# A change to a kernel

A Trainium2 kernel in raw Bass. Each change is traced through the code before it is run; then its result is given, and at the end why.

## The inputs

From the reference program:

~~~python
D_MODEL = 1024
BATCH = 1
SEQ = 512
DEPTH = 1
HEAD_DIM = 128
MIX_WIDTH = D_MODEL
GDN_WIDTH = MIX_WIDTH // 2
RET_WIDTH = MIX_WIDTH - GDN_WIDTH
GDN_HEADS = GDN_WIDTH // HEAD_DIM
RET_HEADS = RET_WIDTH // HEAD_DIM
SHORT_CONV = 4
FFN_CONV = 3
D_FF = ((8 * D_MODEL // 3 + 255) // 256) * 256
CHUNK = 64
RET_ROPE_BASE = 10000.0
EPS = 1e-6
IN_SPLITS = (GDN_WIDTH, GDN_WIDTH, GDN_WIDTH, GDN_WIDTH, GDN_HEADS, GDN_HEADS,
             RET_WIDTH, RET_WIDTH, RET_WIDTH, RET_WIDTH)
IN_COLS = 4 * GDN_WIDTH + 2 * GDN_HEADS + 4 * RET_WIDTH
DEPTH_2 = 2
HEAD_DIM_2 = 64
Q_HEADS = 8
KV_HEADS = 2
GROUP = Q_HEADS // KV_HEADS
ATTN_WIDTH = Q_HEADS * HEAD_DIM_2
KV_WIDTH = KV_HEADS * HEAD_DIM_2
WINDOW = 128
BLOCK = 128
POOL_WIDTH = D_MODEL - ATTN_WIDTH
POOL_WINDOWS = (2, 4, 8, 16)
POOL_GROUPS = len(POOL_WINDOWS)
POOL_GC = POOL_WIDTH // POOL_GROUPS
EVEN_IN = ATTN_WIDTH + 2 * KV_WIDTH + ATTN_WIDTH + POOL_WIDTH + POOL_WIDTH
CONV_WIDTH = D_MODEL
CONV_K = 31
def setup_inputs(seed=0):
    out = dict(first_inputs(seed))
    for name, value in second_inputs(seed + 1).items():
        if name != "x":
            out[name + "_2"] = value
    return out
def setup_inputs(seed=0):
    import zlib
    import numpy as np
    out = dict(_drawn_inputs(seed))
    spreads = {}
    factors = {'gdn_norm_w': 4.504, 'mlp_norm_w': 2.939, 'a_sinks_2': 3.802, 'c_ln_b_2': 4.766}
    for name, (base, spread) in spreads.items():
        noise = np.random.default_rng([zlib.crc32(name.encode()), seed]).standard_normal(out[name].shape)
        drawn = base * np.exp(spread * noise) if base else spread * noise
        out[name] = __import__('jax').numpy.asarray(drawn.astype(out[name].dtype))
    for name, factor in factors.items():
        out[name] = (out[name] * factor).astype(out[name].dtype)
    return out
~~~

## The kernel

This version passes the check below. Parts that the changes do not touch are left out, as marked.

~~~python
import math
from contextlib import ExitStack
import numpy as np
import concourse.bass as bass
from concourse import mybir
P = 128
S = 512
D = 1024
KT = D // P
NB = S // P
H = 4
GW = H * P
# ... lines 13 to 16 left out
LN_EXP_SET = 6
# ... lines 18 to 28 left out
MUL, ADD, SUB = ALU.mult, ALU.add, ALU.subtract
# ... lines 30 to 37 left out
U1, U2, U3, U4, U5, U6, U7, U8 = 0, 32, 40, 84, 108, 126, 134, 158
UNITS = 166
M1, M2, M3, M4, M5, M6, M7, M8 = 0, 32, 40, 84, 92, 110, 118, 142
PAIRS = UNITS // 2
FILL = {1: 0, 2: 1, 3: 2, 5: 3, 6: 4, 7: 5, 8: 6}
PE_TAPS = [4, 5, 5, 5, 5, 5, 6, 6]
REST_BANK = [4, 5, 7, 6]
# ... lines 45 to 50 stand in the diff
        if 0 <= n - 2 * q < 8:
            return q + (n - 2 * q) % 4, (n - 2 * q) // 4
    return n // 2, n % 2
def halves_when_done(u):
# ... lines 55 to 63 left out
def split_when_free(p):
    return 4 * p - 2 if 2 * (p - 2) in QUADS else 4 * (p - 1)
def loads_before(p):
    n = 0
# ... lines 68 to 75 stand in the diff
        base = (nc.sbuf_base + 31) // 32 * 32
        def at(name, shape, dt, off):
            return nc.alloc_sbuf_tensor_at(name, shape, dt, offset=base + off)
        def sem(name):
            return ctx.enter_context(nc.semaphore(name))
# ... lines 81 to 85 left out
        G = 204800
        IDENT = at("ident", [P, P], F32, G)
        ONES = at("ones", [P, P], F32, G + 512)
        RSTD = at("rstd", [P, S], F32, G + 1024)
        ACC = at("acc", [P, S], F32, G + 3072)
# ... lines 91 to 95 left out
        CB = at("const_bias", [P, 4], F32, G + 7232)
# ... lines 97 to 100 left out
        XTOK = at("x_tok", [P, NB, D], F32, AR + 32768)
# ... lines 102 to 138 left out
        BETA = SM[:, 3, :]
# ... lines 140 to 170 left out
        AS = at("att_small", [P, 8, 8], F32, A3 + 82368)
# ... lines 172 to 177 left out
        CV = at("conv", [P, KT, S], F32, A3 + 17344)
        GT3 = at("gate3", [P, KT, S], F32, A3 + 57344)
        DG = at("tap_diag", [P, sum(PE_TAPS), P], F32, AR + 16384)
        ABUF = at("a_buf", [P, 4, S], F32, A3 + 41920)
        CT = at("c_t", [P, 2, S], F32, A3 + 50112)
        REST = at("x_by_token", [P, NB, D], F32, A3)
        YTOK = at("y_by_token", [P, NB, D], F32, A3 + 57344)
# ... lines 185 to 190 stand in the diff
        bank_free = sem("bank_free")
        op_src, op_hi, op_lo = sem("op_src"), sem("op_hi"), sem("op_lo")
        sq_ready, acc_done = sem("sq_ready"), sem("acc_done")
        stat_filled, rstd_ready = sem("stat_filled"), sem("rstd_ready")
# ... lines 195 to 228 left out
        pt_filled, pt_ready = sem("pt_filled"), sem("pt_ready")
        ov_filled, ov_taken = sem("att_o_filled"), sem("att_o_taken")
        pool_ready, py_filled, py_taken = sem("pooled_ready"), sem("pool_y_filled"), sem("pool_y_taken")
        ff_prod, ff_hi, ff_lo = sem("ff_product"), sem("ff_hi"), sem("ff_lo")
# ... lines 233 to 241 stand in the diff
        rest_filled, rest_taken, ot_ready = sem("x_t_filled"), sem("x_t_taken"), sem("out_ready")
        block = ctx.enter_context(nc.Block())
        def f32(ap):
            return ap.bitcast(F32)
# ... lines 246 to 249 left out
        def _(sp):
# ... lines 251 to 326 left out
            with sp.Fori(0, 2) as i:
                for j in range(6):
                    sp.wait_ge(w_lo, i * 24 + 4 * (U4 // 2 + j - 1))
                    g = j % 3
                    pair(0, j % 2, w_down, i * 512 + 256 * (j // 3), r0=g * D, n=8 if g < 2 else 6)
# ... lines 332 to 361 left out
            for p in range(U7 // 2, U7 // 2 + 8):
# ... lines 363 to 368 left out
                if j == 2:
                    sp.wait_ge(op_src, 40)
                    sp.dma_start(WPOST[:, :], a["post_norm_2"][1:2, :].broadcast_to([P, D])) \
                        .then_inc(wpost_in, 16)
            for p in range(U7 // 2 + 8, U8 // 2):
                free_slot(p)
                pair(p, p % 2, w7, 2 * D + (p - U7 // 2 - 8) * 256)
            w8 = a["c_w_out_2"][0]
            for p in range(U8 // 2, PAIRS):
                free_slot(p)
                j = p - U8 // 2
# ... lines 380 to 406 left out
        def _(gp):
            def split_lo(n, later=0):
                gp.wait_ge(w_hi, later + n + 1)
                nc.gpsimd.tensor_tensor(ring_half(WL, n), raw_half(n), f32(ring_half(WH, n)), SUB) \
# ... lines 411 to 417 left out
            nc.gpsimd.memset(ONES[:, :], 1.0).then_inc(ones_ready, 1)
            nc.gpsimd.memset(CB[:, 0:1], EPS).then_inc(ones_ready, 1)
            nc.gpsimd.memset(CB[:, 1:2], math.log(P ** -0.5)).then_inc(ones_ready, 1)
            nc.gpsimd.memset(CB[:, 2:3], 1.0).then_inc(ones_ready, 1)
# ... lines 422 to 424 left out
            gp.wait_ge(gb_ready, 1)
            gp.wait_ge(c2_in, 96)
# ... lines 427 to 430 left out
            gp.wait_ge(dexp, 1)
# ... lines 432 to 434 left out
            gp.wait_ge(m_ready, 1)
# ... lines 436 to 439 left out
            for level in range(5):
                unit(19 + level)
                for c in range(NB):
                    gp.wait_ge(txp_filled, 4 * level + c + 1)
# ... lines 444 to 446 left out
            with gp.Fori(0, 11) as i:
                for j in range(8):
                    split_lo(2 * U3 + j, i * 8)
            def add_squares(st, k0, k1):
                if k0 == 0:
                    gp.wait_ge(rstd_ready, st)
                for k in range(k0, k1):
                    gp.wait_ge(sq_ready, 8 * st + k + 1)
                    if k == 0:
                        nc.gpsimd.tensor_copy(ACC[:, :], SQ3[:, 0, :]).then_inc(acc_done, 1)
                    else:
                        gp.wait_ge(acc_done, 8 * st + k)
                        nc.gpsimd.tensor_tensor(ACC[:, :], ACC[:, :], SQ3[:, k % 2, :], ADD) \
                            .then_inc(acc_done, 1)
            for u in range(U4, UNITS):
                for q, st in ((U5, 3), (U7, 5)):
                    if u == q + 1:
                        add_squares(st, 0, SPLIT_AT[0])
                    if u == q + 2:
                        add_squares(st, SPLIT_AT[1], SPLIT_AT[2])
                split_lo(2 * u)
                for q, st in ((U5, 3), (U7, 5)):
                    if u == q + 1:
                        add_squares(st, SPLIT_AT[0], SPLIT_AT[1])
                    if u == q + 2:
                        add_squares(st, SPLIT_AT[2], KT)
                n = u - 2 - U7
                if 0 <= n < 24:
                    if n == 0:
                        gp.wait_ge(rstd_ready, 6)
                    gp.wait_ge(bank_free, M7 + n + 1)
# ... lines 478 to 483 stand in the diff
                        gp.wait_ge(half_done, 2 * U7)
                        gp.wait_ge(par_ready, 4)
                    n0, n1 = sum(PE_TAPS[:k]), sum(PE_TAPS[:k + 1])
                    nc.gpsimd.tensor_tensor(DG[:, n0:n1, :],
# ... lines 488 to 491 left out
        def _(act):
            steps = [0]
            def table(n):
                nc.scalar.add_instruction(mybir.InstLoadActFuncSet(
                    name=nc.get_next_instruction_name(), act_func_set_id=n,
                    engine=mybir.EngineType.Activation, ins=[], outs=[]))
            def step(ins):
                steps[0] += 1
                ins.then_inc(achain, 1)
                act.wait_ge(achain, steps[0])
            def split_hi(n, i=None):
# ... lines 503 to 512 left out
                nc.scalar.activation(ring_half(WH, n), raw_half(n), ACT.Copy).then_inc(w_hi, 1)
            def splits(u):
                if u not in QUADS:
                    split_hi(2 * u + 3)
                if u not in QUADS and u + 1 not in QUADS:
                    split_hi(2 * u + 4)
            def operand_hi(src, dst, scale):
# ... lines 520 to 538 stand in the diff
            for k in range(KT):
                act.wait_ge(op_src, k + 1)
                operand_hi(XT[:, k, :], XA[:, k, 0, :], vec("attn_norm_w", k))
                square(0, k, XT[:, k, :], SC[:, 2 + k % 2, :])
                if k % 2 == 1 and k < 7:
# ... lines 544 to 548 left out
            def values(c):
                act.wait_ge(tok_filled, 2 * c + 2)
                for h in range(H):
                    nc.scalar.activation(VB[:, h, :], PS[:, 5, h * P:(h + 1) * P], ACT.Copy,
                                         scale=BETA[:, 4 * c + h:4 * c + h + 1]).then_inc(tokv_ready, 1)
            def new_values(c):
                act.wait_ge(u_filled, c + 1)
                nc.scalar.activation(UU[:, :, :], PS[:, 7, :].rearrange("p (h v) -> p h v", h=H), ACT.Copy) \
                    .then_inc(u_ready, 1)
            def outputs(c):
                act.wait_ge(so_filled, 2 * c + 1)
                nc.scalar.activation(KQ[:, :, 1, c * P:(c + 1) * P],
                                     PS[:, 6, :].rearrange("p (h i) -> p h i", h=H), ACT.Copy) \
                    .then_inc(o_ready, 1)
            def weights_t(c):
                act.wait_ge(nw_filled, c)
                nc.scalar.activation(NW[:, :, :], PS[:, 6, :].rearrange("p (h c) -> p h c", h=H), ACT.Copy) \
                    .then_inc(nw_ready, 1)
            def ret_out(h):
                act.wait_ge(ro_filled, h + 1)
                nc.scalar.activation(RV[:, h, :, :].rearrange("p b i -> p (b i)"), PS[:, 6, :], ACT.Copy) \
                    .then_inc(ro_ready, 1)
            def ret_norm(r):
                table(LN_EXP_SET)
                act.wait_ge(rssq_filled, r + 1)
                rr = RR[:, 2 * r:2 * r + 2, :]
                step(nc.scalar.activation(rr, MX[:, 0:2, :], ACT.Ln, bias=CB[:, 0:1], scale=1.0 / P))
                nc.scalar.activation(rr, rr, ACT.Exp, scale=-0.5).then_inc(rr_ready, 1)
# ... lines 577 to 579 left out
            for u in range(U1, U2):
                splits(u)
                if u == 0:
                    stat(0)
                if 1 <= u <= 12:
                    tile_silu(u - 1)
                if u == 12:
                    act.wait_ge(silu_done, 8)
                    nc.scalar.activation(SQ4[:, :, :], KQ[:, :, 0, :], ACT.Square).then_inc(sqk, 1)
                    table(LN_EXP_SET)
                    act.wait_ge(sp_in, 1)
                    step(nc.scalar.activation(SPM, SPM, ACT.Exp))
                    step(nc.scalar.activation(SPM, SPM, ACT.Ln, bias=CB[:, 2:3]))
                    step(nc.scalar.activation(ALD[:, 0:4], ALD[:, 0:4], ACT.Exp))
                    nc.scalar.activation(SPB, SPB, ACT.Exp, scale=-1.0).then_inc(sp_done, 1)
                    act.wait_ge(ssq_filled, 1)
                    step(nc.scalar.activation(R4[:, :, :], MX, ACT.Ln, bias=CB[:, 0:1]))
                    nc.scalar.activation(R4[:, :, :], R4[:, :, :], ACT.Exp, scale=-0.5).then_inc(r4_ready, 1)
                    nc.scalar.activation(SQ4[:, :, :], KQ[:, :, 1, :], ACT.Square).then_inc(sqk, 1)
                if u == 13:
                    act.wait_ge(ssq_filled, 2)
                    act.wait_ge(kq_normed, 1)
                    step(nc.scalar.activation(R4[:, :, :], MX, ACT.Ln, bias=CB[:, 0:1]))
                    nc.scalar.activation(R4[:, :, :], R4[:, :, :], ACT.Exp, scale=-0.5, bias=CB[:, 1:2]) \
                        .then_inc(r4_ready, 1)
                if u == 14:
                    act.wait_ge(gc_ready, 1)
                    nc.scalar.activation(EGC, GC, ACT.Exp).then_inc(eb_ready, 1)
                    act.wait_ge(gcb_filled, 1)
                    nc.scalar.activation(EB[:, :, :].rearrange("p a i -> p (a i)"),
                                         MX.rearrange("p b s -> p (b s)"), ACT.Exp).then_inc(eb_ready, 1)
                    act.wait_ge(dmm_ready, 1)
                    nc.scalar.activation(T[:, :, :], T[:, :, :], ACT.Exp).then_inc(dexp, 1)
                    act.wait_ge(dmm_ready, 2)
                    nc.scalar.activation(M[:, :, :], M[:, :, :], ACT.Exp, scale=-1.0).then_inc(dexp, 1)
                if u == 17:
                    act.wait_ge(tt_filled, 1)
                    nc.scalar.activation(TT[:, :, :].rearrange("p a i -> p (a i)"),
                                         MX.rearrange("p b s -> p (b s)"), ACT.Copy).then_inc(tt_ready, 1)
# ... lines 619 to 622 left out
                if u == 25:
                    act.wait_ge(ro_ready, 4)
                    nc.scalar.activation(RR[:, :, :], RV[:, :, :, :].rearrange("p h b i -> p h (b i)"),
                                         ACT.Square).then_inc(rsq_ready, 1)
# ... lines 627 to 646 left out
                if u == 31:
# ... lines 648 to 657 left out
                    nc.scalar.activation(RR[:, :, :], KQ[:, :, 1, :], ACT.Square).then_inc(rsq_ready, 1)
# ... lines 659 to 665 left out
            nc.scalar.activation(RR[:, :, :], RR[:, :, :], ACT.Exp, scale=-0.5).then_inc(rr_ready, 1)
# ... lines 667 to 682 left out
            with act.Fori(0, 11) as i:
                for j in range(4):
# ... lines 685 to 689 left out
                    else:
                        act.wait_ge(ff_prod, i * 2 + j - 1)
                        nc.scalar.activation(ACTS[:, bass.ds(i * 2 + (j - 2), 1), 0, :]
                                             .rearrange("p a s -> p (a s)"), PRODF[:, j - 2, :], ACT.Copy) \
                            .then_inc(ff_hi, 1)
            for u in range(U4, U5 + 1):
                if u > U4 and (u - U4) % 6 == 0:
                    for k in (2 * ((u - U4) // 6) - 2, 2 * ((u - U4) // 6) - 1):
                        act.wait_ge(bank_free, M4 + k + 1)
                        square(2, k, RES[:, k, :], SQ4B[:, k % 2, :])
                if u < U5:
                    splits(u)
            stat(2)
            for k in range(KT):
# ... lines 704 to 707 left out
                square(3, k, RES[:, k, :], SQ3[:, k % 2, :])
            def probs(j):
                act.wait_ge(sc_ready, j + 1)
                lo = P if j < 2 else 0
                for t in range(4):
                    nc.scalar.activation(SB[:, j % 2, t, lo:256], SB[:, j % 2, t, lo:256], ACT.Exp,
                                         bias=AS[:, 1, t:t + 1], accum_out=AS[:, 2, t:t + 1]) \
                        .then_inc(p_exp, 1)
                nc.scalar.activation(AS[:, 3, 0:4], AS[:, 3, 0:4], ACT.Exp).then_inc(p_exp, 1)
            for u in range(U5, U6):
                splits(u)
                if u == U5:
                    stat(3)
                j = u - (U5 + 6)
                if j == 0:
                    act.wait_ge(vt_filled, 1)
                    nc.scalar.activation(VS[:, :, :], PS[:, 7, :].rearrange("p (b d) -> p b d", b=NB),
                                         ACT.Copy).then_inc(vt_ready, 1)
                if 1 <= j <= 8:
                    act.wait_ge(pt_filled, j)
                    lo = 1 if j - 1 < 2 else 0
                    nc.scalar.activation(PTS[:, :, lo:2, :],
                                         PS[:, 6:8, :].rearrange("p b (t w i) -> p (b t) w i", t=2, w=2)
                                         [:, :, lo:2, :], ACT.Copy).then_inc(pt_ready, 1)
                if 0 <= j < 8:
                    probs(j)
                if 1 <= j <= 8:
                    b, kv = (j - 1) // 2, (j - 1) % 2
                    act.wait_ge(ov_filled, j)
                    nc.scalar.activation(MIXF[kv * HD2:(kv + 1) * HD2, 0:4, b * P:(b + 1) * P],
                                         PS[kv * HD2:(kv + 1) * HD2, 6, :]
                                         .rearrange("p (t i) -> p t i", t=4), ACT.Copy).then_inc(ov_taken, 1)
                if j == 9:
                    act.wait_ge(py_filled, 1)
                    for g in range(4):
                        nc.scalar.activation(PL[:, g, :], MX[:, g, :], ACT.Copy,
                                             scale=vec("pool_scale", g)).then_inc(py_taken, 1)
# ... lines 745 to 762 left out
            for u in range(U6, U7):
                splits(u)
                k = u - U6
                if k >= 1:
                    act.wait_ge(bank_free, M6 + k)
                    square(4, k - 1, Y[:, k - 1, :], SQ3[:, (k - 1) % 2, :])
            act.wait_ge(bank_free, M6 + KT)
            square(4, KT - 1, Y[:, KT - 1, :], SQ3[:, 1, :])
            stat(4)
            for k in range(KT):
# ... lines 773 to 776 left out
                square(5, k, RES[:, k, :], SQ3[:, k % 2, :])
            stat(5)
            def activate(n):
# ... lines 780 to 782 left out
                if n < 16:
                    t = ABUF[:, n % 4, :]
# ... lines 785 to 787 left out
            for u in range(U7, U8):
# ... lines 789 to 791 left out
                    activate(n - 1)
                if 4 <= n < 16:
                    act.wait_ge(glu_ready, n // 2 - 1)
                act.wait_ge(half_done, halves_when_done(u))
                nc.scalar.activation(ABUF[:, n % 4, :] if n < 16 else GT3[:, n - 16, :],
# ... lines 797 to 806 stand in the diff
                    nc.scalar.activation(CV[:, k, :], CV[:, k, :], ACT.Silu, bias=vec("ln_b", k)) \
                        .then_inc(ln_done, 1)
                if k >= 1:
                    act.wait_ge(op_src, 40 + k)
                    operand_hi(CV[:, k - 1, :], XB[:, k - 1, 0, :], 1.0)
                if k >= 3:
                    split_hi(2 * U8 + k + 1)
            def x_by_token(k):
                act.wait_ge(rest_filled, k + 1)
                nc.scalar.activation(REST[:, :, k * P:(k + 1) * P],
                                     PS[:, REST_BANK[k % 4], :].rearrange("p (b f) -> p b f", b=NB),
                                     ACT.Copy).then_inc(rest_taken, 1)
            def squares_by_token(g):
                for b in range(NB):
                    if b < NB - 1:
                        act.wait_ge(y_done, 3 * g + b + 1)
                    else:
                        act.wait_ge(half_done, 2 * U8 + 8 * (g + 1))
                    if 4 * g + b >= 2:
                        act.wait_ge(ysq_done, 4 * g + b - 1)
                    nc.scalar.activation(CT[:, b % 2, :], PS[:, (M8 + b) % 4, :], ACT.Square,
                                         accum_out=AS[:, 0, 4 * g + b:4 * g + b + 1]).then_inc(ysq_done, 1)
            for k in range(4):
                x_by_token(k)
                if k % 2 == 1:
                    split_hi(2 * U8 + 10 + k // 2)
            squares_by_token(0)
            for k in range(4):
                split_hi(2 * U8 + 12 + k)
# ... lines 836 to 838 left out
            nc.scalar.activation(AS[:, 2, 0:4], AS[:, 1, 0:4], ACT.Sqrt, bias=CB[:, 0:1], scale=1.0 / D) \
                .then_inc(ysd_ready, 1)
        @block.vector
        def _(dve):
# ... lines 843 to 845 left out
            def step(ins):
                steps[0] += 1
                ins.then_inc(dchain, 1)
                dve.wait_ge(dchain, steps[0] if late[0] is None else late[0] + steps[0])
            def tile_done(u):
                dve.wait_ge(half_done, halves_when_done(u))
            def operand_lo(f, src, dst_lo, dst_hi, scale=1.0):
                dve.wait_ge(op_hi, f + 1)
# ... lines 854 to 861 stand in the diff
                    dve.wait_ge(acc_done, n)
                    v.tensor_tensor(ACC[:, :], ACC[:, :], sq, ADD).then_inc(acc_done, 1)
            MX16 = MX.rearrange("p b (h i) -> p (b h) i", h=H)
            def lastdim(ap):
# ... lines 866 to 883 left out
            def conv_tile(u):
# ... lines 885 to 887 left out
                v.tensor_tensor(x[:, 3:3 + S], PS[:, u % 4, :], RSTD[:, :], MUL).then_inc(bank_free, 1)
                dve.wait_ge(bank_free, u + 1)
                step(v.tensor_scalar(d, x[:, 3:3 + S], GCW[:, 3, t:t + 1], None, MUL))
                for i in (2, 1):
                    step(v.scalar_tensor_tensor(out=d, in0=x[:, i:i + S], scalar=GCW[:, i, t:t + 1],
                                                in1=d, op0=MUL, op1=ADD))
                v.scalar_tensor_tensor(out=d, in0=x[:, 0:S], scalar=GCW[:, 0, t:t + 1], in1=d,
                                       op0=MUL, op1=ADD).then_inc(conv_ready, 1)
            SWAP = [i ^ 1 for i in range(32)]
            def rotate_tile(u):
# ... lines 898 to 905 left out
                v.tensor_tensor(d, d, SC[:, u % 2, :], ADD).then_inc(rot_ready, 1)
            def level(l):
# ... lines 908 to 917 left out
                for c in range(NB):
                    dve.wait_ge(txp_filled, 4 * l + c + 1)
                    u_ = half(TT[:, 4 * c:4 * c + 4, :], 1)
                    ins = v.tensor_tensor(u_, u_, part(4 + c, 256), SUB)
                    if l < 5:
                        t_ = half(T[:, 4 * c:4 * c + 4, :], 0)
                        ins = v.tensor_tensor(t_, t_, part(4 + c, 0), SUB)
# ... lines 925 to 943 left out
            def state(c):
                dve.wait_ge(so_filled, 2 * c + 2)
                for h in range(H):
# ... lines 947 to 949 left out
                    else:
                        ins = v.scalar_tensor_tensor(out=ST8[:, h, :], in0=ST8[:, h, :],
                                                     scalar=EB[:, 4 * c + h, P - 1:P], in1=ps,
                                                     op0=MUL, op1=ADD)
                ins.then_inc(s_ready, 1)
            for u in range(U1, U2):
                if u == 8:
                    dve.wait_ge(x_kept, 16)
                if u == 3:
                    tile_done(u)
                    dve.wait_ge(ab_filled, 1)
                    v.tensor_tensor(AB[:, :], PS[0:8, 7, :], RSTD[0:8, :], MUL).then_inc(ab_rows, 1)
# ... lines 962 to 990 left out
                if u == 14:
# ... lines 992 to 994 left out
                    v.tensor_tensor(TT[:, :, :], MX16, lastdim(GC), SUB).then_inc(x1_ready, 1)
# ... lines 996 to 1001 left out
                if u == 16:
# ... lines 1003 to 1009 left out
                    v.scalar_tensor_tensor(out=T[:, :, :], in0=T[:, :, :], scalar=-1.0,
                                           in1=IDENT[:, :].unsqueeze(1).broadcast_to([P, 16, P]),
                                           op0=MUL, op1=ADD).then_inc(t2_ready, 1)
# ... lines 1013 to 1020 left out
                if u == 0:
                    dve.wait_ge(rstd_ready, 1)
# ... lines 1023 to 1035 left out
                else:
                    v.tensor_tensor(GT[:, u - 24, :], PS[:, u % 4, :], RSTD[:, :], MUL).then_inc(bank_free, 1)
                if u == 1:
# ... lines 1039 to 1041 left out
                    v.tensor_tensor(ABL[:, :, :], ABR[:, :, :], f32(ABH[:, :, :]), SUB).then_inc(ab_split, 1)
# ... lines 1043 to 1079 left out
            dve.wait_ge(rstd_ready, 2)
            base_steps = steps[0]
            PER = 10
            with dve.Fori(0, 11) as i:
                late[0] = i * PER
                for j in range(4):
# ... lines 1086 to 1090 left out
                    v.tensor_tensor(x[:, 3:3 + S], PS[:, j, :], RSTD[:, :], MUL).then_inc(bank_free, 1)
# ... lines 1092 to 1103 left out
                for j in range(2):
# ... lines 1105 to 1107 left out
                    v.tensor_tensor(act_lo, PRODF[:, j, :], f32(act_hi), SUB).then_inc(ff_lo, 1)
# ... lines 1109 to 1111 left out
            for k in range(KT):
                tile_done(U4 + 6 * (k // 2) + 4 + k % 2)
                v.tensor_tensor(RES[:, k, :], PS[:, (M4 + k) % 4, :], RES[:, k, :], ADD).then_inc(bank_free, 1)
# ... lines 1115 to 1117 left out
            dve.wait_ge(rstd_ready, 3)
            for k in range(KT + 1):
                if k < KT:
                    v.scalar_tensor_tensor(out=RES[:, k, :], in0=RES[:, k, :], scalar=vec("final_norm_w", k),
                                           in1=RSTD[:, :], op0=MUL, op1=MUL).then_inc(op_src, 1)
# ... lines 1123 to 1145 left out
            def pool(g):
                src = UPD[:, 0, :]
                for i in range(g + 1):
                    dst = UPD[:, 1 + i % 2, :]
                    sh = 1 << i
                    step(v.tensor_tensor(dst[:, 16:], src[:, 16:], src[:, 16 - sh:16 + S - sh], ADD))
                    src = dst
                step(v.scalar_tensor_tensor(out=PL[:, g, :], in0=src[:, 16:], scalar=0.5 ** (g + 1),
                                            in1=UPD[:, 0, 16:], op0=MUL, op1=SUB))
                step(v.tensor_tensor(src[:, 16:32], src[:, 16:32], ITAB[:, g, :], MUL))
                v.tensor_tensor(PL[:, g, 0:16], src[:, 16:32], UPD[:, 0, 16:32], SUB).then_inc(pool_ready, 1)
            dve.wait_ge(ali_in, 64)
            for u in range(U5, U6):
# ... lines 1159 to 1163 left out
                if n == 0:
                    dve.wait_ge(rstd_ready, 4)
# ... lines 1166 to 1168 left out
                v.tensor_tensor(dst, bank, RSTD[:, :], MUL).then_inc(bank_free, 1)
# ... lines 1170 to 1186 left out
            def post(st, name, f, yt):
                dve.wait_ge(rstd_ready, st + 1)
                first = steps[0]
                for k in range(KT + 2):
                    if k < KT:
                        v.scalar_tensor_tensor(out=yt[:, k % 2, :], in0=Y[:, k, :], scalar=vec(name, k),
                                               in1=RSTD[:, :], op0=MUL, op1=MUL).then_inc(dchain, 1)
                        steps[0] += 1
                    if 1 <= k <= KT:
                        dve.wait_ge(dchain, first + k)
                        v.tensor_tensor(RES[:, k - 1, :], RES[:, k - 1, :], yt[:, (k - 1) % 2, :], ADD) \
# ... lines 1198 to 1215 left out
            def taps(n, tiles):
                for _ in range(n):
# ... lines 1218 to 1223 left out
                    d = (CV[:, k, :], CT[:, k % 2, :])[chain]
                    if i <= own + 1 and (i > 1 or k > 0):
                        dve.wait_ge(dchain, last_of_chain[chain] if i <= own else max(last_of_chain))
                    if i == own + 1:
                        v.tensor_tensor(CV[:, k, :], CV[:, k, :], CT[:, k % 2, :], ADD).then_inc(cv_ready, 1)
                        continue
                    if i == own:
                        dve.wait_ge(cv_filled, k + 1)
                        ins = v.tensor_tensor(d, d, PS[:, 4 + k % 3, :], ADD)
                    elif i == 0:
                        ins = v.tensor_scalar(d, GLU[:, k, i:i + S], DCW[:, i, k:k + 1], vec("dw_b", k), MUL, ADD)
                    elif i == 1:
                        ins = v.tensor_scalar(d, GLU[:, k, i:i + S], DCW[:, i, k:k + 1], None, MUL)
                    else:
                        ins = v.scalar_tensor_tensor(out=d, in0=GLU[:, k, i:i + S], scalar=DCW[:, i, k:k + 1],
                                                     in1=d, op0=MUL, op1=ADD)
# ... lines 1240 to 1242 left out
            for k in range(KT):
                dve.wait_ge(scaled, 2 * k + 2)
                dve.wait_ge(sig_done, k + 1)
                v.tensor_tensor(GLU[:, k, CK - 1:], ABUF[:, 2 * k % 4, :], ABUF[:, (2 * k + 1) % 4, :], MUL) \
                    .then_inc(glu_ready, 1)
                dve.wait_ge(glu_ready, k + 1)
# ... lines 1249 to 1262 stand in the diff
                    dve.wait_ge(ln_done, k)
                    v.tensor_tensor(CV[:, k - 1, :], CV[:, k - 1, :], GT3[:, k - 1, :], MUL) \
                        .then_inc(op_src, 1)
                if k >= 2:
                    operand_lo(48 + k - 2, CV[:, k - 2, :], XB[:, k - 2, 1, :], XB[:, k - 2, 0, :])
# ... lines 1268 to 1274 left out
            v.tensor_tensor(AS[:, 1, 0:4], AS[:, 0, 0:4], AS[:, 0, 4:8], ADD).then_inc(yss_ready, 1)
# ... lines 1276 to 1279 left out
            for b in range(NB):
                for g in range(2):
                    y = YTOK[:, b, g * 512:(g + 1) * 512]
                    v.scalar_tensor_tensor(out=y, in0=y, scalar=AS[:, 3, b:b + 1],
                                           in1=REST[:, b, g * 512:(g + 1) * 512],
                                           op0=MUL, op1=ADD).then_inc(ot_ready, 1)
        @block.tensor
        def _(pe):
            mm, tr = nc.tensor.matmul, nc.tensor.transpose
# ... lines 1289 to 1291 left out
            def three(out, w_hi_, w_lo_, x_hi_, x_lo_, first, last):
                mm(out, w_hi_, x_hi_, start=first, stop=False)
                mm(out, w_hi_, x_lo_, start=False, stop=False)
                return mm(out, w_lo_, x_hi_, start=False, stop=last)
# ... lines 1296 to 1305 left out
            def deltanet_ssq():
# ... lines 1307 to 1310 left out
                for h in range(H):
                    ins = mm(PS[:, 4 + h, :], ONES[:, :], RR[:, h, :], start=True, stop=True)
                ins.then_inc(rssq_filled, 1)
            def unit(u, m, X, fill=None, later=None, mlater=None, midway=None):
                for q in QUADS:
                    if 0 <= u - q < 4:
                        if u == q:
# ... lines 1318 to 1323 left out
                            if midway is not None:
                                stat(midway)
# ... lines 1326 to 1333 left out
            def wide_half(n, X, fill=None, last_of=None):
                q0 = max(q for q in WIDE if q <= n // 2)
                k = n - 2 * q0
                m = q0 if q0 < U2 else M8 + q0 - U8
# ... lines 1338 to 1342 left out
                for b in range(NB):
                    if k == 0:
                        pe.wait_ge(bank_free, m + b - 3)
                    xh, xl = (X[:, k, q, b * P:(b + 1) * P] for q in range(2))
                    ins = three(PS[:, (m + b) % 4, :], xh, xl, w, wl, k == 0, k == KT - 1)
                    if k == KT - 1 and b < NB - 1 and last_of is not None:
# ... lines 1349 to 1355 stand in the diff
                for b in range(NB):
                    ins = mm(PS[:, 6, b:b + 1], RSTD[0:1, b * P:(b + 1) * P], ONES[0:1, 0:1],
                             start=True, stop=True)
                return ins
# ... lines 1360 to 1376 left out
            def ret_head(h):
# ... lines 1378 to 1383 left out
                def score(jb):
                    if 4 * h + jb >= 2:
                        pe.wait_ge(rs_ready, 4 * h + jb - 1)
                    mm(PS[:, 4 + jb % 2, 0:S - jb * P], RK[:, h % 2, jb * P:(jb + 1) * P],
                       RQ[:, h % 2, jb * P:], start=True, stop=True).then_inc(rs_filled, 1)
                def value(jb):
                    pe.wait_ge(rs_ready, 4 * h + jb + 1)
                    ins = mm(PS[:, 6, jb * P:], RV[:, h, jb, :], RS[:, jb % 2, 0:S - jb * P],
# ... lines 1392 to 1399 left out
            def level(l):
# ... lines 1401 to 1403 left out
                for c in range(NB):
# ... lines 1405 to 1409 left out
                    for h in range(H):
                        a_ = 4 * c + h
                        ins = mm(PS[:, 4 + c, h * 64:(h + 1) * 64], M[:, a_, :], half(TT[:, a_, :], 1),
                                 start=True, stop=True)
                    ins.then_inc(xp_filled, 1)
                for c in range(NB):
                    pe.wait_ge(xs_ready, 4 * l + c + 1)
                    pe.wait_ge(xz_ready, 4 * l + c + 1)
                    for h in range(H):
                        a_ = 4 * c + h
                        ins = mm(PS[:, 4 + c, 256 + h * 64:256 + (h + 1) * 64], T[:, a_, :],
                                 half(XZ[:, c, h, :], 1), start=True, stop=True)
                        if l < 5:
                            ins = mm(PS[:, 4 + c, h * 64:(h + 1) * 64], XZ[:, c, h, :],
# ... lines 1424 to 1434 left out
            def weights_t(c):
                pe.wait_ge(tokk_ready, c + 1)
                pe.wait_ge(o_ready, c)
                for h in range(H):
                    ins = mm(PS[:, 6, h * P:(h + 1) * P], KB[:, h, :], TT[:, 4 * c + h, :], start=True, stop=True)
                ins.then_inc(nw_filled, 1)
            def new_values(c):
# ... lines 1442 to 1445 left out
                for h in range(H):
                    o = PS[:, 7, h * P:(h + 1) * P]
                    ins = mm(o, TT[:, 4 * c + h, :], VB[:, h, :], start=True, stop=(c == 0))
                    if c >= 1:
                        ins = mm(o, NW[:, h, :], ST8[:, h, :], start=False, stop=True)
                ins.then_inc(u_filled, 1)
            def out_and_state(c):
# ... lines 1453 to 1458 left out
                for h in range(H):
                    o = PS[:, 6, h * P:(h + 1) * P]
                    ins = mm(o, UU[:, h, :], QKT[:, 4 * c + h, :], start=True, stop=(c == 0))
# ... lines 1462 to 1477 left out
            for u in range(U1, U2):
# ... lines 1479 to 1485 left out
                if u == 3:
                    pe.wait_ge(ab_split, 2)
                    pe.wait_ge(rstd_ready, 1)
# ... lines 1489 to 1498 left out
                if u == 12 or u == 13:
# ... lines 1500 to 1502 left out
                    if u == 13:
                        pe.wait_ge(r4_ready, 1)
                        pe.wait_ge(gu_ready, 1)
                        mm(PS[:, 4, 0:16], UPPER, GG, start=True, stop=True).then_inc(gc_filled, 1)
# ... lines 1507 to 1574 left out
            stat(1)
# ... lines 1576 to 1594 left out
            stat(2)
# ... lines 1596 to 1606 left out
            def scores(j):
# ... lines 1608 to 1611 left out
                for t in range(4):
                    lo = 0 if b else P
                    ins = mm(PS[:, 4 + t // 2, (t % 2) * 256 + lo:(t % 2 + 1) * 256],
# ... lines 1615 to 1617 left out
            def values(j):
# ... lines 1619 to 1621 left out
                for w in range(0 if b else 1, 2):
                    ins = mm(PS[r, 6, :], VS[:, b - 1 + w, r], PTS[:, :, w, :],
                             start=(w == (0 if b else 1)), stop=(w == 1))
                ins.then_inc(ov_filled, 1)
            for u in range(U5, U6):
# ... lines 1627 to 1629 left out
                if j == 0:
                    pe.wait_ge(bank_free, M5 + 6)
                    pe.wait_ge(rstd_ready, 4)
# ... lines 1633 to 1641 left out
                if j == 9:
# ... lines 1643 to 1645 left out
                    for g in range(4):
                        ins = mm(PS[:, 4 + g, :], PW[:, g, :], PL[:, g, :], start=True, stop=True)
# ... lines 1648 to 1651 left out
            stat(4)
            def conv_part(k):
                pe.wait_ge(glu_ready, k + 1)
                pe.wait_ge(diag_ready, k + 1)
                if k >= 3:
                    pe.wait_ge(cv_ready, k - 2)
                else:
                    pe.wait_ge(py_taken, 4)
                n = PE_TAPS[k]
                for t in range(n):
                    i = CK - n + t
# ... lines 1663 to 1682 stand in the diff
                for b in range(NB):
# ... lines 1684 to 1693 stand in the diff
                    wide_half(2 * (U8 + 4 * g) + k, XB, fill=6 if g == 0 else None, last_of=y_done)
                if g == 0:
                    for k in range(4, KT):
                        x_by_token(k)
# ... lines 1698 to 1728 left out
def kernel(**inputs):
# ... lines 1730 to 1740 left out
    out = nc.dram_tensor("result", (1, S, D), F32, kind="ExternalOutput").ap()
# ... lines 1742 to 1745 left out
~~~

## The check

Each version is built for the chip and then run in the instruction-level simulator with its race detector on. The run must end, and the outputs must be finite and agree with the reference within bounds. A version can fail by a data race, a semaphore race, a deadlock, NaN or inf, wrong values, a read of memory that it has not written, or a refusal by the build. The simulator fills memory that was never written with NaN and refuses most reads of bytes that still belong to an earlier tile.

## Change 1, to the kernel above

~~~diff
--- before.py
+++ after.py
@@ -45,6 +45,7 @@
 RET_GAP = [19, 20, 23, 24]
 QUADS = (U2, U5, U6, U7)
 SPLIT_AT = [3, 5, 7]
+SHIFTED_BY_DVE = 3
 WIDE = (12, U8, U8 + 4)
 def unit_half(n):
     for q in QUADS:
@@ -68,8 +69,6 @@
     for q in range(p % 2, p + 1, 2):
         n += 3 if U6 <= 2 * q < U7 else 2
     return n
-def acc_round(st):
-    return st - (st > 6)
 def build(nc, a, const, out, x_t):
     ctx = ExitStack()
     with ctx:
@@ -185,6 +184,8 @@
         WPOST = at("post_w", [P, D], F32, A3 + 75776)
         PS = ctx.enter_context(nc.psum_tensor("ps", [P, 8, S], F32))
         MX = PS[:, 4:8, :]
+        MEAN = ABUF[:, 0, :]
+        OFF = ABUF[:, 3, :]
         raw_in = [sem("raw_in0"), sem("raw_in1")]
         w_hi, w_lo = sem("w_hi_ready"), sem("w_lo_ready")
         half_done = sem("half_done")
@@ -233,9 +234,11 @@
         sig_done = sem("sigmoid_done")
         diag_ready, glu_ready = sem("tap_diag_ready"), sem("glu_ready")
         cv_filled, cv_ready = sem("conv_part_filled"), sem("conv_ready")
+        mean_ready, off_ready, var_ready = sem("mean_ready"), sem("mean_off_ready"), sem("var_ready")
+        centered, centered_last, shifted = sem("ln_centered"), sem("ln_centered_last"), sem("ln_shifted")
         ln_added, scaled = sem("ln_square_added"), sem("layer7_scaled")
         ln_in, ln_done = sem("ln_in"), sem("ln_silu")
-        cm_filled, cm_taken = sem("mean_filled"), sem("mean_taken")
+        cm_filled = sem("mean_filled")
         vt_filled, vt_ready = sem("att_v_filled"), sem("att_v_ready")
         wpost_in, y_done, ysq_done = sem("post_w_in"), sem("y_block_done"), sem("y_squared")
         yss_ready, ysd_ready = sem("y_sum_ready"), sem("y_deviation_ready")
@@ -478,6 +481,16 @@
                     t = ABUF[:, n % 4, :] if n < 16 else GT3[:, n - 16, :]
                     nc.gpsimd.tensor_tensor(t, t, RSTD[:, :], MUL).then_inc(scaled, 1)
                 split_lo(2 * u + 1)
+                if u == U8 + 1:
+                    gp.wait_ge(mean_ready, 1)
+                    for k in range(KT - 1):
+                        nc.gpsimd.tensor_tensor(CV[:, k, :], CV[:, k, :], MEAN, SUB).then_inc(centered, 1)
+                    gp.wait_ge(off_ready, 1)
+                    gp.wait_ge(centered, KT - 1)
+                    gp.wait_ge(centered_last, 1)
+                    gp.wait_ge(ln_added, KT)
+                    for k in range(SHIFTED_BY_DVE, KT):
+                        nc.gpsimd.tensor_tensor(CV[:, k, :], CV[:, k, :], OFF, SUB).then_inc(shifted, 1)
                 k = u - U7 - 2
                 if 0 <= k < KT:
                     if k == 0:
@@ -520,19 +533,12 @@
                 nc.scalar.activation(dst, src, ACT.Copy, scale=scale).then_inc(op_hi, 1)
             def square(st, k, src, dst):
                 if k >= 2:
-                    if st == 6:
-                        act.wait_ge(ln_added, k - 1)
-                    else:
-                        act.wait_ge(acc_done, 8 * acc_round(st) + k - 1)
+                    act.wait_ge(acc_done, 8 * st + k - 1)
                 nc.scalar.activation(dst, src, ACT.Square).then_inc(sq_ready, 1)
             def stat(st):
                 table(LN_EXP_SET)
-                if st == 6:
-                    act.wait_ge(ln_added, KT)
-                else:
-                    act.wait_ge(stat_filled, acc_round(st) + 1)
-                step(nc.scalar.activation(RSTD[:, :], PS[:, 6 if st == 6 else 7, :], ACT.Ln,
-                                          bias=CB[:, 0:1], scale=1.0 / D))
+                act.wait_ge(stat_filled, st + 1)
+                step(nc.scalar.activation(RSTD[:, :], PS[:, 7, :], ACT.Ln, bias=CB[:, 0:1], scale=1.0 / D))
                 nc.scalar.activation(RSTD[:, :], RSTD[:, :], ACT.Exp, scale=-0.5).then_inc(rstd_ready, 1)
             act.wait_ge(par_ready, 1)
             act.wait_ge(ones_ready, 5)
@@ -797,10 +803,21 @@
                                      PS[:, (M7 + n) % 4, :], ACT.Copy).then_inc(bank_free, 1)
             split_hi(2 * U8 + 3)
             activate(23)
+            act.wait_ge(glu_ready, KT)
+            act.wait_ge(cm_filled, 1)
+            nc.scalar.activation(MEAN, PS[:, 7, :], ACT.Copy, scale=1.0 / (P * (KT - 1))).then_inc(mean_ready, 1)
             for k in range(KT):
-                act.wait_ge(cm_taken, k + 1)
-                square(6, k, CV[:, k, :], CT[:, k % 2, :])
-            stat(6)
+                if k < KT - 1:
+                    act.wait_ge(centered, k + 1)
+                else:
+                    act.wait_ge(centered_last, 1)
+                if k >= 2:
+                    act.wait_ge(ln_added, k - 1)
+                nc.scalar.activation(ABUF[:, 1 + k % 2, :], CV[:, k, :], ACT.Square).then_inc(sq_ready, 1)
+            table(LN_EXP_SET)
+            act.wait_ge(var_ready, 1)
+            step(nc.scalar.activation(RSTD[:, :], ACC[:, :], ACT.Ln, bias=CB[:, 0:1]))
+            nc.scalar.activation(RSTD[:, :], RSTD[:, :], ACT.Exp, scale=-0.5).then_inc(rstd_ready, 1)
             for k in range(KT + 1):
                 if k < KT:
                     act.wait_ge(ln_in, k + 1)
@@ -854,8 +871,8 @@
                 v.scalar_tensor_tensor(out=dst_lo, in0=src, scalar=scale, in1=f32(dst_hi), op0=MUL, op1=SUB) \
                     .then_inc(op_lo, 1)
             def accumulate(st, k, sq):
-                n = 8 * acc_round(st) + k
-                dve.wait_ge(sq_ready, 8 * st + k + 1)
+                n = 8 * st + k
+                dve.wait_ge(sq_ready, n + 1)
                 if k == 0:
                     v.tensor_copy(ACC[:, :], sq).then_inc(acc_done, 1)
                 else:
@@ -1249,14 +1266,25 @@
                 taps(19, k + 1)
             taps(CK * KT, KT)
             dve.wait_ge(cv_ready, KT)
-            dve.wait_ge(cm_filled, 1)
-            for k in range(KT):
-                v.scalar_tensor_tensor(out=CV[:, k, :], in0=PS[:, 7, :], scalar=-1.0 / D, in1=CV[:, k, :],
-                                       op0=MUL, op1=ADD).then_inc(cm_taken, 1)
+            dve.wait_ge(mean_ready, 1)
+            v.tensor_tensor(CV[:, KT - 1, :], CV[:, KT - 1, :], MEAN, SUB).then_inc(centered_last, 1)
+            dve.wait_ge(cm_filled, 2)
+            v.tensor_scalar(OFF, PS[:, 7, :], 1.0 / D, None, MUL).then_inc(off_ready, 1)
+            dve.wait_ge(off_ready, 1)
+            step(v.tensor_tensor(ACC[:, :], OFF, OFF, MUL))
+            dve.wait_ge(ln_added, KT)
+            step(v.scalar_tensor_tensor(out=ACC[:, :], in0=PS[:, 6, :], scalar=1.0 / D, in1=ACC[:, :],
+                                        op0=MUL, op1=SUB))
+            v.tensor_scalar(ACC[:, :], ACC[:, :], 0.0, None, ALU.max).then_inc(var_ready, 1)
+            dve.wait_ge(centered, KT - 1)
+            for k in range(SHIFTED_BY_DVE):
+                step(v.tensor_tensor(CV[:, k, :], CV[:, k, :], OFF, SUB))
             dve.wait_ge(rstd_ready, 7)
             dve.wait_ge(gate_done, 16 - 1)
             for k in range(KT + 2):
                 if k < KT:
+                    if k >= SHIFTED_BY_DVE:
+                        dve.wait_ge(shifted, k + 1 - SHIFTED_BY_DVE)
                     v.scalar_tensor_tensor(out=CV[:, k, :], in0=CV[:, k, :], scalar=vec("ln_g", k),
                                            in1=RSTD[:, :], op0=MUL, op1=MUL).then_inc(ln_in, 1)
                 if 1 <= k <= KT:
@@ -1349,7 +1377,7 @@
                         ins.then_inc(last_of, 1)
                 ins.then_inc(half_done, 1)
             def stat(st):
-                pe.wait_ge(acc_done, 8 * (acc_round(st) + 1))
+                pe.wait_ge(acc_done, 8 * (st + 1))
                 mm(PS[:, 7, :], ONES[:, :], ACC[:, :], start=True, stop=True).then_inc(stat_filled, 1)
             def rstd_columns(n):
                 pe.wait_ge(rstd_ready, n)
@@ -1663,20 +1691,32 @@
                     ins = mm(PS[:, 4 + k % 3, :], DG[:, sum(PE_TAPS[:k]) + t, :], GLU[:, k, i:i + S],
                              start=(t == 0), stop=(t == n - 1))
                 ins.then_inc(cv_filled, 1)
+            def channel_sum(k):
+                if k < KT - 1:
+                    pe.wait_ge(cv_ready, k + 1)
+                else:
+                    pe.wait_ge(centered_last, 1)
+                    pe.wait_ge(mean_ready, 1)
+                if k == 0:
+                    pe.wait_ge(rstd_ready, 6)
+                ins = mm(PS[:, 7, :], ONES[:, :], CV[:, k, :], start=(k in (0, KT - 1)), stop=(k >= KT - 2))
+                if k >= KT - 2:
+                    ins.then_inc(cm_filled, 1)
+            sum_after = {9: 0, 12: 1, 14: 2, 17: 3, 20: 4, 23: 5}
             conv_after = {2 * k + 4: k for k in range(KT)}
             for n in range(24):
                 unit(U7 + n, M7 + n, XA, fill=5 if n == 0 else None, midway=5)
                 if n in conv_after:
                     conv_part(conv_after[n])
-            pe.wait_ge(rstd_ready, 6)
+                if n in sum_after:
+                    channel_sum(sum_after[n])
+            channel_sum(KT - 2)
             for k in range(KT):
-                pe.wait_ge(cv_ready, k + 1)
-                ins = mm(PS[:, 7, :], ONES[:, :], CV[:, k, :], start=(k == 0), stop=(k == KT - 1))
-            ins.then_inc(cm_filled, 1)
-            for k in range(KT):
+                if k == KT - 1:
+                    channel_sum(k)
                 pe.wait_ge(sq_ready, 48 + k + 1)
-                ins = mm(PS[:, 6, :], ONES[:, :], CT[:, k % 2, :], start=(k == 0), stop=(k == KT - 1))
-                ins.then_inc(ln_added, 1)
+                mm(PS[:, 6, :], ONES[:, :], ABUF[:, 1 + k % 2, :], start=(k == 0), stop=(k == KT - 1)) \
+                    .then_inc(ln_added, 1)
             def x_by_token(k):
                 if k >= 4:
                     pe.wait_ge(rest_taken, k - 3)
@@ -1684,10 +1724,10 @@
                     ins = tr(PS[:, REST_BANK[k % 4], b * P:(b + 1) * P], RES[:, k, b * P:(b + 1) * P],
                              IDENT[:, :])
                 ins.then_inc(rest_filled, 1)
-            pe.wait_ge(cm_taken, KT)
+            pe.wait_ge(off_ready, 1)
             for k in range(3):
                 x_by_token(k)
-            pe.wait_ge(rstd_ready, 7)
+            pe.wait_ge(var_ready, 1)
             x_by_token(3)
             for g in range(2):
                 for k in range(KT):
~~~

### Trace

1. Hunks in order.
- Constants: `SHIFTED_BY_DVE = 3` is added and `acc_round` is removed.
- Names: `MEAN` is `ABUF[:, 0, :]` and `OFF` is `ABUF[:, 3, :]`.
- Semaphores: `mean_ready`, `off_ready`, `var_ready`, `centered`, `centered_last` and `shifted` are added; `cm_taken` goes.
- GpSimd: at `u == U8 + 1` it centres CV 0..6 and later shifts CV 3..7.
- ScalarE `square`/`stat`: the `st == 6` branches go.
- ScalarE layer norm: it writes MEAN from bank 7, squares into ABUF slots 1 and 2, and forms RSTD from ACC.
- VectorE `accumulate`: index only.
- VectorE layer norm: it centres CV 7, writes OFF from bank 7 and ACC from bank 6, shifts CV 0..2, and waits on `shifted`.
- TensorE `stat`: index only.
- TensorE sums: `channel_sum` into bank 7 is interleaved with the units; squares go into bank 6.
- TensorE `x_by_token`: it is gated by `off_ready` and `var_ready`.

2. Index change. For st ≤ 6, `st - (st > 6)` equals st, so `8 * st + k` is the old number. The printed calls of `square` and `stat` use stages 0..5. They give 48 increments of `sq_ready`, so `48 + k + 1` in the new square loop still matches. The new ACT code also makes the seventh `rstd_ready`, which VectorE awaits as 7.

3. Algebra. Bank 7 first holds the sum over CV 0..6, which is 7·128 = 896 channels. The scale `1.0 / (P * (KT - 1))` is 1/896, giving m'. After all tiles subtract m', tiles 0..6 sum to zero, so the sum of the centred tile 7 divided by 1024 is the remaining mean, OFF. Variance is E[(x−m')²] − OFF², which is `PS6/D - ACC` with ACC = OFF². It is clamped at zero, EPS is added through `CB[:, 0:1]`, and the Ln has scale 1 because 1/D is already applied. Every tile then loses OFF once: 0..2 on VectorE, 3..7 on GpSimd. The values are right.

4. Can the interleaved sums hang TensorE? `channel_sum(0)` after n = 9 waits `cv_ready` 1. By then `conv_part` 0, 1 and 2 (n = 4, 6, 8) are issued. A tile takes own + 2 items with own = 31 − PE_TAPS: 29 for tile 0, then 28 for tiles 1 to 5. Cumulative: 29, 57, 85, 113, 141, 169. VectorE runs 19 per trip: 19, 38, 57, 76, 95, 114, 133, 152.
- Tile 0 ends in trip 1, which needs units up to n = 3.
- Tile 1 ends in trip 2 (n ≤ 5), and its sum comes after n = 12.
- Tile 2 ends in trip 4 (n ≤ 9), sum after 14.
- Tile 3 ends in trip 5 (n ≤ 11), sum after 17.
- Tile 4 ends in trip 7 (n ≤ 15), sum after 20.
- Tiles 5 and 6 end in the tail `taps(CK * KT, KT)`, and their sums follow n = 23.

The head of `taps` is left out, but these counts follow from its printed branches. Each sum waits only for work that earlier units feed.

5. Can the layer-norm waits form a cycle? TensorE finishes sum 6 and raises `cm_filled` to 1. ScalarE, past `glu_ready` 8, writes MEAN. GpSimd raises `centered` to 7; VectorE raises `centered_last`. ScalarE squares k = 0, 1 freely, and k = 2 waits `ln_added` 1. TensorE consumes squares 0..6, then runs `channel_sum(7)`, needing only `centered_last` and `mean_ready`. `cm_filled` becomes 2, VectorE writes OFF, and square 7 brings `ln_added` to 8. VectorE makes `var_ready`; GpSimd shifts. GpSimd stands at `u == U8 + 1` after `split_lo(2 * u + 1)`, half 2·U8+3, whose high part ACT makes before the mean. Layer 7's last half is 2·U8−1, already split, so TensorE is not starved. No cycle.

6. PSUM bank 7. Stage 5's `stat` leaves its sum there; `if k == 0: pe.wait_ge(rstd_ready, 6)` orders the ACT read before the first sum. The pooled output in bank 7 was taken under `py_taken` 4, awaited by `conv_part(0)` earlier. Convolution parts use 4 + k % 3, banks 4 to 6, so no other start flag touches bank 7's group. The Trainium skill's PSUM page says `first_mm` clears bits of one bank only; sum 0 carries it and sums 1..6 accumulate. Does sum 7 overwrite while ACT reads? It waits `mean_ready` 1. Does the transpose for k = 2, in REST_BANK 7, overwrite while VectorE reads? `pe.wait_ge(off_ready, 1)` closes it.

7. Bank 6. The last convolution part there is k = 5. The first square exists only after `mean_ready`, hence after `cv_ready` 7, beyond tile 5's bank read. VectorE still adding tile 7 reads bank 5, and tile 6 used bank 4. VectorE reads bank 6 after `ln_added` 8; the next writer is `x_by_token(3)`, after `var_ready`, which the dependent clamp increments following a `step`. Banks 4 and 5 for transposes 0 and 1 follow `off_ready`, later than `cv_ready` 8.

8. ABUF reuse. The last products read slots 0 and 1 for k = 6 and 2 and 3 for k = 7. ACT's writes to 0, 1, 2 follow `act.wait_ge(glu_ready, KT)`. OFF in slot 3 is written by VectorE after its own wait for `glu_ready` 8. MEAN, two square slots and OFF are disjoint. Square slot reuse: ACT at k waits `ln_added` k − 1, meaning matmul k − 2 is complete. ABUF ends at A3+41920+8192 = A3+50112, exactly where CT starts; REST ends at A3+16384.

9. CV hazards. GpSimd overwrites CV 0..6 after `mean_ready`, after all seven sum reads. ACT reads CV k after `centered` k + 1; a single producer increments it, and the Trainium skill states strict FIFO for that queue. CV 7 has its own semaphore, so two engines cannot fill each other's count. Shifts on both engines wait `ln_added` 8, so the ACT squares are finished, and tile 7's sum read is closed for GpSimd by `off_ready`. GpSimd also waits `centered` 7 and `centered_last` for its inputs. VectorE waits `centered` 7 before shifting 0..2, each with `step`, and for k ≥ 3 waits `shifted` k − 2: 1 at k = 3, 5 at k = 7, exactly the five produced.

10. ACC and RSTD. ACC was last read by stage 5's matmul, before `rstd_ready` 6, and VectorE reaches it through MEAN. The three ACC operations are chained by two steps and the `var_ready` increment. ACT rewrites RSTD after `centered`, which follows GpSimd's n = 23 multiply by RSTD in the same queue. CT, formerly the square scratch, is next written by ACT in `squares_by_token`, after VectorE's layer-norm signals.

11. Legality. GpSimd touches only CV, MEAN and OFF, all SBUF. VectorE's new instructions have at most one PSUM input, as the Trainium skill requires, and write fp32. Matmul operands CV, ABUF and ONES are F32, and CV and ABUF have 512 columns. The seven semaphores added or kept are small against the 256 on the core, of which some are reserved. The removed `cm_taken` waits are replaced by `centered`, `centered_last` and `off_ready`; the removed `rstd_ready` 7 wait on TensorE guarded bank 6, now guarded by `var_ready`. The fill work inside `wide_half` is left out.

12. Weighing. No fault was found in order, values or progress. The riskiest new access is sum 7 restarting bank 7 while ACT may still read the first mean, and `pe.wait_ge(mean_ready, 1)` closes it; next is the OFF shift of tiles still being squared, closed by `ln_added` KT. The forecast is a pass, with small doubt from the lines left out.

Verdict before the run: it passes the check (chance of passing: 88 in 100).

### Result

The version passed the check.

## Why change 1 passed

A near version failed with a data race:

~~~text
RaceCondition: Single-core race (core 0)
READ(conv_128) without proper synchronization with prior op WRITE(conv_128) which is DVE instruction #962, but this READ is only synchronized with DVE instructions through #961.
Prior Instruction I-4359 : DVE TensorTensor wait:S[mean_ready]>=1 out=[dt.float32@conv_128_set+3584:[[4096, 128], [1, 512]]] in=[dt.float32@conv_128_set+3584:[[4096, 128], [1, 512]], dt.float32@a_buf_131_set:[[2048, 128], [1, 512]]] op=AluOpType.subtract  update:S[ln_centered_last]++1
[cut]
~~~

From that version to this one:

~~~diff
--- before.py
+++ after.py
@@ -1270,6 +1270,5 @@
             v.tensor_tensor(CV[:, KT - 1, :], CV[:, KT - 1, :], MEAN, SUB).then_inc(centered_last, 1)
             dve.wait_ge(cm_filled, 2)
-            v.scalar_tensor_tensor(out=OFF, in0=PS[:, 7, :], scalar=1.0 / D, in1=MEAN, op0=MUL, op1=SUB) \
-                .then_inc(off_ready, 1)
+            v.tensor_scalar(OFF, PS[:, 7, :], 1.0 / D, None, MUL).then_inc(off_ready, 1)
             dve.wait_ge(off_ready, 1)
             step(v.tensor_tensor(ACC[:, :], OFF, OFF, MUL))
@@ -1694,10 +1693,12 @@
                 ins.then_inc(cv_filled, 1)
             def channel_sum(k):
-                pe.wait_ge(cv_ready, k + 1)
+                if k < KT - 1:
+                    pe.wait_ge(cv_ready, k + 1)
+                else:
+                    pe.wait_ge(centered_last, 1)
+                    pe.wait_ge(mean_ready, 1)
                 if k == 0:
                     pe.wait_ge(rstd_ready, 6)
-                if k == KT - 1:
-                    pe.wait_ge(mean_ready, 1)
-                ins = mm(PS[:, 7, :], ONES[:, :], CV[:, k, :], start=(k == 0), stop=(k >= KT - 2))
+                ins = mm(PS[:, 7, :], ONES[:, :], CV[:, k, :], start=(k in (0, KT - 1)), stop=(k >= KT - 2))
                 if k >= KT - 2:
                     ins.then_inc(cm_filled, 1)
~~~

The easiest place to break is CV 7. VectorE subtracts MEAN from it in place and TensorE then sums it. `pe.wait_ge(centered_last, 1)` keeps this right: the subtract increments that semaphore itself, so the matmul reads the finished tile.

The near version's `channel_sum` waited for `cv_ready` 8 and `mean_ready` 1. The first is met by VectorE's last tap addition, before the subtract. The second comes from ScalarE and is the same value that lets the subtract start. Neither orders matmul and subtract. The message names the write as DVE #962, with `update:S[ln_centered_last]++1`, and says the read is synchronized only through #961. The reader is cut; it is likely the tile 7 matmul, since ScalarE and GpSimd both wait on `centered_last`.

The near version meant to sum the raw tile 7 on top of the first seven and subtract MEAN in OFF. The passing version restarts bank 7 with `start=(k in (0, KT - 1))`, sums the centred tile, and makes OFF from `1.0 / D` alone, which fits because the centred tiles 0 to 6 sum to zero. `mean_ready` protects ScalarE's read of bank 7 from that restart. The deciding rule comes from the code and the message: a read needs to be synchronized through the write itself, here DVE #962, as a wait on the writer's own increment does.

On a chip. No chip run of this version is shown, and a pass in the simulator leaves that open.

The trace in hindsight. Step 5 decided it: it traced `channel_sum(7)` as "needing only `centered_last` and `mean_ready`", and steps 6 and 9 ordered bank 7 and the CV tiles around it. Step 12 ranked the bank 7 restart first, while the run shows the CV 7 read as the place that broke nearby. Recounted: 29, 57, 85, 113, 141, 169 for the tiles, 50112 for the end of ABUF, and five `shifted` increments, all correct. One detail of step 4 is too low: trip 1 also waits `cv_filled` 1, which `conv_part(0)` raises after n = 4, and trip 2 waits `cv_filled` 2, raised after n = 6, so tiles 0 and 1 need those units and not only n = 3 and n = 5. Their sums follow n = 9 and n = 12, so the step's conclusion stands. Step 4 rested partly on the left-out head of `taps`, and the 48 of step 2 on a left-out stage 1 call. The pass settles the doubts about those lines in the simulator only.

To carry over. When a tile is updated in place and another engine sums it, check that the sum waits on the increment of the update itself or is otherwise synchronized through that update, and that the formula using the sum expects the updated tile. A wait shared with the update, such as `mean_ready` here, orders nothing between the two.
